# A change to a kernel

A Trainium2 kernel in raw Bass. Each change is traced through the code before it is run; then its result is given, and at the end why.

## The inputs

From the reference program:

~~~python
D_MODEL = 1024
BATCH = 1
SEQ = 256
DEPTH = 1
HEAD_DIM = 64
FOX_HEADS = 8
NSA_HEADS = 8
NSA_GROUPS = 2
NSA_HPG = NSA_HEADS // NSA_GROUPS
BRANCH_WIDTH = 512
N_BRANCH = 2
N_NSA_BRANCH = 3
ROPE_DIM = HEAD_DIM // 4
ROPE_THETA = 500000.0
Q_BLOCK = 128
CMP_LEN = 32
CMP_STRIDE = 16
CMP_HIDDEN = 2 * HEAD_DIM
SLC_LEN = 64
SLC_TOP = 16
WINDOW = 512
FORGET_BIAS_INIT = 4.0
FORCED_SCORE = 1e9
NEG_INF = -1e30
PEER_HEADS = 8
N_KEYS = 128
N_EXPERTS = N_KEYS * N_KEYS
PEER_QDIM = 256
PEER_TOPK = 16
PEER_CHUNK = 128
RMS_EPS = 1e-6
KV_WIDTH = NSA_GROUPS * HEAD_DIM
IN_SPLITS = (BRANCH_WIDTH, BRANCH_WIDTH, BRANCH_WIDTH, FOX_HEADS, BRANCH_WIDTH,
             KV_WIDTH, KV_WIDTH, KV_WIDTH, KV_WIDTH, KV_WIDTH, KV_WIDTH,
             NSA_HEADS * N_NSA_BRANCH, N_BRANCH * D_MODEL)
D_IN = sum(IN_SPLITS)
DELTA_HEAD_DIM = 128
DELTA_WIDTH = D_MODEL // 2
N_DELTA_HEADS = DELTA_WIDTH // DELTA_HEAD_DIM
SHORT_CONV = 5
CHUNK = 64
POOL_WINDOWS = (2, 4, 8, 16)
def setup_inputs(seed=0):
    out = dict(first_inputs(seed))
    for name, value in second_inputs(seed + 1).items():
        if name != "x":
            out[name + "_2"] = value
    return out
def setup_inputs(seed=0):
    import zlib
    import numpy as np
    out = dict(_drawn_inputs(seed))
    spreads = {}
    factors = {'norm_mix': 4.918,
     'fox_f_bias': 16.986,
     'nsa_cmp_pos': 7.747,
     'norm_ffn': 17.191,
     'norm_mix_w_2': 3.113,
     'head_norm_w_2': 5.809,
     'pool_scale_2': 4.03,
     'norm_ffn_w_2': 4.252,
     'norm_final_w_2': 8.081}
    for name, (base, spread) in spreads.items():
        noise = np.random.default_rng([zlib.crc32(name.encode()), seed]).standard_normal(out[name].shape)
        drawn = base * np.exp(spread * noise) if base else spread * noise
        out[name] = __import__('jax').numpy.asarray(drawn.astype(out[name].dtype))
    for name, factor in factors.items():
        out[name] = (out[name] * factor).astype(out[name].dtype)
    return out
~~~

## The kernel

This version passes the check below. Parts that the changes do not touch are left out, as marked.

~~~python
import concourse.bass as bass
from concourse import mybir
from contextlib import ExitStack
F32 = mybir.dt.float32
F32R = mybir.dt.float32r
U32 = mybir.dt.uint32
ALU = mybir.AluOpType
ACT = mybir.ActivationFunctionType
AX = mybir.AxisListType
P = 128
D = 1024
KB = D // P
S = 256
NT = S // P
HW = 1024
PW = 2048
BANK = 512
DH = 64
HEADS = 8
NCMP, CMP_LEN, CMP_STRIDE = 15, 32, 16
TOPK = 16
NKEYS = 128
NEXP, CAP = 16, 32
EPS = 1e-6
NEG = -1e30
SCALE = DH ** -0.5
RING1, RING2, RING3 = 4, 8, 16
# ... lines 28 to 34 left out
class Carve:
    def __init__(self, tile):
        self.tile, self.at = tile, 0
    def __call__(self, *shape):
        n = 1
        for x in shape:
            n *= x
        part = self.tile[:, self.at:self.at + n]
        self.at += n
        names = "abcd"[:len(shape)]
        if len(shape) > 1:
            part = part.rearrange(f"p ({' '.join(names)}) -> p {' '.join(names)}", **dict(zip(names, shape)))
        return part
# ... lines 48 to 53 left out
    def issue(self, sync, g, src, turn=0):
# ... lines 55 to 59 left out
def build_kernel(nc, A, out):
    ctx = ExitStack()
    with ctx:
        def sb(stack, name, shape, dt=F32):
            return stack.enter_context(nc.sbuf_tensor(name, shape, dt))
        stage_sems = []
        def lasting_sem(name):
            return ctx.enter_context(nc.semaphore(name))
# ... lines 68 to 75 left out
        ident = sb(ctx, "ident", [P, P])
# ... lines 77 to 79 left out
        ps = ctx.enter_context(nc.psum_tensor("ps", [P, 8, BANK], F32))
        arena = sb(ctx, "arena", [P, NKEYS * S])
# ... lines 82 to 88 left out
        def link(eng, name, s):
            old = links.get(name)
            links[name] = Link(eng, s, old.n if old else 0)
            return links[name]
        class T:
            pass
        T.nc, T.A, T.ctx, T.sb, T.sem, T.link, T.ps = nc, A, ctx, sb, sem, link, ps
        T.chain_act, T.chain_dve = chain_act, chain_dve
        T.ident, T.h, T.gains, T.ss = ident, h, gains, ss
        T.out, T.arena = out, arena
        T.ring1, T.ring2_sems, T.ring3_sems = ring1, ring2_sems, ring3_sems
        def stream1(g):
            return A["stream1"][g]
        T.stream1 = stream1
        def stream2(g):
            return A["stream2"][g]
        T.stream2 = stream2
# ... lines 106 to 119 left out
        T.hT_stack = ExitStack()
        T.hT = sb(T.hT_stack, "hT", [P, KB, S])
        T.split_stack = ExitStack()
# ... lines 123 to 127 left out
        T.hT = sb(ctx, "hT2", [P, KB, S])
# ... lines 129 to 131 left out
    T.parts = r("h_parts", (2, KB, S))
    T.w_parts = r("w_parts", (2, 2, HW))
def front(T, name, gain, ring, g0, groups, small, refill, xs=None):
    nc, ps, hT, h, ss = T.nc, T.ps, T.hT, T.h, T.ss
# ... lines 136 to 141 left out
    per = 2 if ring.slots == RING1 else 1
    n_split = sum(g[1] for g in groups if g[0] == "F")
    stack = ExitStack()
# ... lines 145 to 148 left out
        for mode, pieces, dst, func in groups:
# ... lines 150 to 162 left out
    with nc.Block() as block:
# ... lines 164 to 167 left out
        def _(act):
# ... lines 169 to 189 left out
            def body(group, p, n, i):
                mode, dst, func = group
# ... lines 192 to 201 left out
        def _(dve):
# ... lines 203 to 209 left out
            def split_low(u, i):
                dve.wait_ge(w_high, i * 8 + (u + 1))
                high, low = parts_of(u)
# ... lines 213 to 227 left out
        def _(pe):
# ... lines 229 to 239 left out
            def body(group, p, n, i):
                mode, bank = group[0], n % 4
                pe.wait_ge(bank_free, i * 4 + (KB + n - 3))
                for half in range(2):
# ... lines 244 to 256 left out
                    if per == 2:
                        ring.arrived(pe, g, i * 2)
                        w = raw(2 * n + half)
                        for t in range(NT):
                            at = t * S + half * P
# ... lines 262 to 278 left out
FQ, FK, NQ, KSL, KWN, KC, VC, MERGE = 0, 4, 8, 12, 14, 16, 17, 18
# ... lines 280 to 285 left out
def mixer1(T):
    nc, A, ps, sem = T.nc, T.A, T.ps, T.sem
    stack = ExitStack()
    sb = lambda name, shape: T.sb(stack, name, shape)
    h, hT, ident, ring = T.h, T.hT, T.ident, T.ring1
# ... lines 291 to 303 left out
    loads = [(small_w[:, :, :], "small_w"), (tables[:, :, :], "tables"), (tables_cmp[:, :, :], "tables_cmp"),
# ... lines 305 to 348 left out
    def gate_split_low(pool, u):
        pool.wait_ge(gate_high, u + 1)
        high, low = gate_parts(u)
# ... lines 352 to 364 left out
    def gate_keep(act, pair):
        act.wait_ge(gate_done, 2 * pair + 2)
        at = MERGE + 2 * pair
        nc.scalar.activation(proj[:, at:at + 2, :].rearrange("p b s -> p (b s)"), ps[:, 7, :], ACT.Copy).then_inc(gate_kept, 1)
    with nc.Block() as block:
# ... lines 370 to 378 left out
        def _(pe):
# ... lines 380 to 385 left out
            def compress(i):
# ... lines 387 to 389 left out
                for ll in range(8):
                    for grp in range(2):
                        lo, at = DH * grp, 64 * grp + 32 * (ll % 2)
# ... lines 393 to 415 left out
            for j in range(2):
                pe.wait_ge(hsum_ready, j + 1)
                for grp in range(2):
                    for par in range(2):
                        at = 64 * grp + 32 * par
# ... lines 421 to 507 left out
FOX, CMP, SLC, WIN = range(4)
def attention(T, stack, proj, vtok, gates, clog, kcmp, vcmp, causal, mask_cmp, sel8,
              gate_split_high, gate_split_low, gate_unit, gate_keep):
    nc, A, ps, sem = T.nc, T.A, T.ps, T.sem
# ... lines 512 to 531 left out
    with nc.Block() as block:
# ... lines 533 to 541 left out
        def _(pe):
# ... lines 543 to 545 left out
            def score(n):
# ... lines 547 to 550 left out
                rows = slice(t * P, (t + 1) * P)
                for hp in range(2):
                    pair = 2 * hg + hp
                    halves = [(par, slice(DH * par, DH * (par + 1)), 2 * pair + par, sc(n)[:, par, hp, 0:w]) for par in range(2)]
# ... lines 555 to 566 left out
            def transposes(n):
# ... lines 568 to 572 left out
                for q in range(4):
                    for b in range(blocks):
                        cols = slice(0, NCMP) if kind == CMP else slice(b * P, (b + 1) * P)
                        rows = NCMP if kind == CMP else P
                        at = ps[0:rows, 4 + q // 2, (q % 2) * S + b * P:(q % 2) * S + (b + 1) * P]
                        last = nc.tensor.transpose(at, lg[:, n % LB, q, cols], T.ident[:, :])
                last.then_inc(pt_ps, 1)
            def values(n):
# ... lines 581 to 587 left out
                rows = NCMP if kind == CMP else P
# ... lines 589 to 635 left out
        def _(act):
# ... lines 637 to 644 left out
            def evacuate(n):
# ... lines 646 to 649 left out
                rows, blocks = (NCMP, 1) if kind == CMP else (P, t + 1)
                src = ps[0:rows, 4:6, :].rearrange("p c (q b s) -> p (c q) b s", q=2, b=2)[:, :, 0:blocks, :]
# ... lines 652 to 674 left out
    h, ident = T.h, T.ident
    with nc.Block() as block:
# ... lines 677 to 681 left out
        def _(pe):
# ... lines 683 to 695 left out
            for c in range(8):
# ... lines 697 to 699 left out
                for t in range(NT):
                    at = t * S + (c % 2) * P
# ... lines 702 to 727 left out
def peer(T):
    nc, A, ps, sem, ring = T.nc, T.A, T.ps, T.sem, T.ring1
    h, hT, ident, ss = T.h, T.hT, T.ident, T.ss
    arena = T.arena
    stack = ExitStack()
# ... lines 733 to 751 left out
    spare = T.sb(stack, "peer_slot", [P, 2 * D])
# ... lines 753 to 770 left out
    with nc.Block() as block:
# ... lines 772 to 793 left out
        def _(pe):
# ... lines 795 to 817 left out
            def scores(hd):
# ... lines 819 to 821 left out
                for t in range(NT):
                    for c in range(2):
                        at = (2 * t + c) * NKEYS
# ... lines 825 to 897 left out
        def _(dve):
# ... lines 899 to 905 left out
            def split_low(u):
                dve.wait_ge(w_high, u + 1)
                high, low = parts_of(u)
# ... lines 909 to 935 left out
            def pairs(u):
# ... lines 937 to 952 left out
            def experts_of(u):
                full = [P, 2, TOPK, TOPK]
# ... lines 955 to 1022 left out
            for t in range(NT):
                nc.vector.tensor_tensor(h[:, t, :], h[:, t, :], ps[:, 4 + 2 * t:6 + 2 * t, :].rearrange("p b d -> p (b d)"),
                                        ALU.add).then_inc(peer_res, 1)
# ... lines 1026 to 1028 left out
def norm_tokens(T, name, sync_extra):
    nc, A, ps, sem, h, ss = T.nc, T.A, T.ps, T.sem, T.h, T.ss
    stack = ExitStack()
# ... lines 1032 to 1035 left out
    with nc.Block() as block:
# ... lines 1037 to 1048 left out
        def _(dve):
            link = T.link(dve, "dve", T.chain_dve)
            dve.wait_ge(squares, NT)
            nc.vector.tensor_scalar(ss[:, 2:4], ss[:, 0:2], 1.0 / D, EPS, ALU.mult, ALU.add).then_inc(mean, 1)
# ... lines 1053 to 1070 left out
DHEADS, DK, CH = 4, 128, 64
NU = NT * 2 * DHEADS
# ... lines 1073 to 1075 left out
LEVELS = 6
def second_block(T):
    nc, A, ps, sem = T.nc, T.A, T.ps, T.sem
    h, hT, ident = T.h, T.hT, T.ident
    ring = T.ring2 = Ring(T.arena[:, 0:RING2 * PW].rearrange("p (n c) -> p n c", n=RING2), RING2, *T.ring2_sems)
    high = T.arena[:, RING2 * PW:]
    T.expert_ring = ExpertRing(T.arena, *T.ring3_sems)
# ... lines 1083 to 1086 left out
    stack = ExitStack()
    sb = lambda name, *shape: T.sb(stack, name, [P, *shape])
    high_c = Carve(high)
    utok = high_c(2, NT, 256)
    pool_m = high_c(NT, 4, S)
    qkv = high_c(12, S)
    more = Carve(high[:, 8192:])
    vT = more(DHEADS, S)
    xs = more(NT, D)
# ... lines 1096 to 1102 stand in the diff
    ab_w = sb("ab_w", KB, 16)
    pool_w = sb("pool_w", 4, P)
    pool_scale = sb("pool_scale", 4)
    head_norm = sb("head_norm", 1)
# ... lines 1107 to 1113 stand in the diff
    c2 = sem("second_consts")
    def refill(sync):
        for dst, name in loads:
            sync.dma_start(dst, A[name]).then_inc(c2, 16)
        for g in range(RING2, G2_EXP):
            ring.issue(sync, g, T.stream2(g))
    def small(pe, done):
        pe.wait_ge(c2, 16 * len(loads))
        for t in range(NT):
# ... lines 1123 to 1132 left out
    T.low = T.sb(stack, "low", [P, 4 * PW])
# ... lines 1134 to 1140 left out
    qkT = qk_high(2, DHEADS, S)
    part = lambda i: (qkT[:, i, :, :], qkT[:, i, :, :], vT[:, :, :])[i] if i < 2 else vT[:, :, :]
    abr = sb("abr", 6, NT, 2, DHEADS)
    beta, g_ = abr[:, 4, :, :, :], abr[:, 5, :, :, :]
# ... lines 1145 to 1147 left out
    pool_ps, pool_sb, pool2_ps, g_in, g_exp, al_exp, a_in = (sem(f"pl_{n}") for n in ("ps", "sb", "ps2", "g_in", "g_exp", "al_exp", "a_in"))
    with nc.Block() as block:
        @block.scalar
        def _(act):
            link = T.link(act, "act", T.chain_act)
            for b in range(8):
                nc.scalar.activation(part(b // 4)[:, b % 4, :], qkv[:, b, :], ACT.Copy, scale=conv_w[:, b, 2:3]).then_inc(centre, 1)
# ... lines 1155 to 1159 left out
            nc.scalar.activation(abr[:, 0, :, :, :], ab[:, :, :, 0, :], ACT.Copy).then_inc(a_in, 1)
            nc.scalar.activation(beta, ab[:, :, :, 1, :], ACT.Sigmoid).then_inc(ab_in, 1)
# ... lines 1162 to 1171 left out
            nc.scalar.activation(a_log[:, :], a_log[:, :], ACT.Exp).then_inc(al_exp, 1)
# ... lines 1173 to 1175 left out
            for n, b in enumerate((2, 3, 0, 1)):
                act.wait_ge(kv_ps, n + 1)
                nc.scalar.activation(tok2[:, b // 2, b % 2, :, :], ps[:, 4 + b, :].rearrange("p (h d) -> p h d", h=DHEADS),
                                     ACT.Copy).then_inc(kv_sb, 1)
            act.wait_ge(pool_ps, 4)
            nc.scalar.activation(dp[:, :, :].rearrange("p g s -> p (g s)"), ps[:, 0:2, :].rearrange("p b c -> p (b c)"),
                                 ACT.Copy).then_inc(pool_sb, 1)
# ... lines 1183 to 1186 left out
        def _(dve):
# ... lines 1188 to 1203 left out
            nc.vector.tensor_tensor(abr[:, 0, :, :, :], abr[:, 0, :, :, :], dtb, ALU.add).then_inc(g_in, 1)
# ... lines 1205 to 1210 left out
            nc.vector.tensor_scalar(rs[:, :], ps[:, 0, 0:16], EPS, None, ALU.add).then_inc(ss_sb, 1)
# ... lines 1212 to 1214 left out
            for i in range(2):
                nc.vector.tensor_tensor(diag[:, 8 * i:8 * i + 8, :], ident[:, :].unsqueeze(1).broadcast_to([P, 8, P]),
                                        rs[:, 8 * i:8 * i + 8].unsqueeze(2).broadcast_to([P, 8, P]), ALU.mult).then_inc(diag_ready, 1)
# ... lines 1218 to 1228 left out
        def _(pe):
            for b in range(DHEADS):
                pe.wait_ge(taps_ready, b + 1)
                for n, tap in enumerate((2, 0, 1, 3, 4)):
                    off = tap - 2
                    lo, hi = max(0, -off), min(S, S - off)
                    at = (b % 2) * S
# ... lines 1236 to 1252 left out
            for b in (2, 3, 0, 1):
                if b == 0:
                    pe.wait_ge(kv_ready, 4)
                src = (qkT[:, 1, :, :], vT[:, :, :])[b // 2]
                for hd in range(DHEADS):
                    last = nc.tensor.transpose(ps[:, 4 + b, hd * P:(hd + 1) * P], src[:, hd, (b % 2) * P:(b % 2 + 1) * P], ident[:, :])
                last.then_inc(kv_ps, 1)
            for i in range(4):
                for t in range(NT):
                    last = nc.tensor.matmul(ps[:, i // 2, (i % 2) * S:(i % 2 + 1) * S], utok[:, i // 2, t, (i % 2) * P:(i % 2 + 1) * P],
                                            pool_m[:, t, i, :], start=(t == 0), stop=(t == NT - 1))
                last.then_inc(pool_ps, 1)
            pe.wait_ge(pool_sb, 1)
# ... lines 1266 to 1318 stand in the diff
        def _(pool):
# ... lines 1320 to 1372 stand in the diff
    with nc.Block() as block:
        @block.gpsimd
        def _(pool):
            for n in range(STEPS):
                lev, b = n // 4, n % 4
                if n >= 2:
# ... lines 1379 to 1385 stand in the diff
                    nc.gpsimd.tensor_tensor(grp(kdec, g), tok2[:, 0, g // 2, :, :],
                                            scal[:, 2, 4 * g:4 * g + 4].unsqueeze(2).broadcast_to([P, 4, P]), ALU.mult)
        @block.tensor
        def _(pe):
            def inner(n):
                lev, b = n // 4, n % 4
                pe.wait_ge(alt_ready, n + 1)
                if n >= 2:
                    if n - 2 < 4:
                        pe.wait_ge(x_done, xs_after(n - 2))
                    else:
                        pe.wait_ge(p_sb, n - 5)
# ... lines 1398 to 1405 stand in the diff
                if lev == 0:
                    return
                pe.wait_ge(p_sb, n - 3)
# ... lines 1409 to 1417 stand in the diff
                if n + 1 < STEPS:
                    inner(n + 1)
                outer(n)
        @block.scalar
        def _(act):
            for n in range(4, STEPS):
# ... lines 1424 to 1452 stand in the diff
    wu_ps, w_sb, u_sb, v_ps, v_sb, s_ps, s_sb, o_ps, o_sb, o_sum, on_sq, on_ps, on_ms, on_rt, on_r, o_ready = (sem(f"scan_{n}") for n in (
        "wu_ps", "w_sb", "u_sb", "v_ps", "v_sb", "s_ps", "s_sb", "o_ps", "o_sb", "o_sum", "on_sq", "on_ps", "on_ms", "on_rt", "on_r", "o_ready"))
    on_diag, on_bc = sem("scan_on_diag"), sem("scan_on_bc")
    orn = T.sb(stack, "orn", [P, 8])
    odiag = kb_[:, 0:8, :]
    steps = [(st, d) for st in range(4) for d in range(2)]
    def place(st, d):
        c = st if d == 0 else 3 - st
        t, lo = c // 2, CH * (c % 2)
        return c, (2 * t + d) * 4, slice(lo, lo + CH), t, c % 2
    with nc.Block() as block:
        @block.tensor
        def _(pe):
# ... lines 1466 to 1476 stand in the diff
                    pe.wait_ge(u_sb, b)
            pe.wait_ge(w_sb, 4)
            for st in range(4):
                both = [(2 * st + d, d, *place(st, d)) for d in range(2)]
                if st:
                    pe.wait_ge(s_sb, 2 * st)
                    for q in range(4):
                        for n, d, c, u0, cols, t, half in both:
# ... lines 1485 to 1487 left out
                pe.wait_ge(v_sb, 2 * st + 2)
                if st < 3:
                    for q in range(4):
                        for n, d, c, u0, cols, t, half in both:
                            last = nc.tensor.matmul(ps[:, 6 + d, q * P:(q + 1) * P], kdec[cols, u0 + q, :], vnew[cols, d, q, :], start=True, stop=True)
                            if q == 3:
                                last.then_inc(s_ps, 1)
                if st:
                    pe.wait_ge(o_sb, 2 * st)
                for q in range(4):
                    dst = [ps[:, 4 + d, q * CH:(q + 1) * CH] for d in range(2)]
                    if st:
# ... lines 1500 to 1506 stand in the diff
            for hd in range(DHEADS):
                for t in range(NT):
                    last = nc.tensor.matmul(ps[:, 0, hd * NT + t:hd * NT + t + 1], od[:, 1, hd, t * P:(t + 1) * P], ones[:, 0:1],
                                            start=True, stop=True)
            last.then_inc(on_ps, 1)
            for b in range(2):
                pe.wait_ge(on_diag, b + 1)
                nc.tensor.matmul(ps[:, 2 + b, :], ones[:, :], odiag[:, 4 * b:4 * b + 4, :].rearrange("p a c -> p (a c)"),
                                 start=True, stop=True).then_inc(on_bc, 1)
        @block.vector
        def _(dve):
# ... lines 1518 to 1524 stand in the diff
                for n, d, c, u0, cols, t, half in both:
                    if st:
                        dve.wait_ge(v_ps, n - 1)
                        dve.wait_ge(o_ps, n - 1)
                        nc.vector.tensor_tensor(vnew[cols, d, :, :], u_[cols, u0:u0 + 4, :], bank4(2 + d)[cols], ALU.subtract).then_inc(v_sb, 1)
                    else:
                        nc.vector.tensor_copy(vnew[cols, d, :, :], u_[cols, u0:u0 + 4, :]).then_inc(v_sb, 1)
                for n, d, c, u0, cols, t, half in both:
# ... lines 1533 to 1535 left out
                    if st == 0:
                        nc.vector.tensor_copy(state[:, d, :, :], bank4(6 + d)).then_inc(s_sb, 1)
# ... lines 1538 to 1549 left out
            nc.vector.tensor_scalar(orn[:, :], ps[:, 0, 0:8], 1.0 / DK, EPS, ALU.mult, ALU.add).then_inc(on_ms, 1)
            link(nc.vector.scalar_tensor_tensor(o, o, head_norm[:, 0:1], z[:, :, :], ALU.mult, ALU.mult))
            dve.wait_ge(on_rt, 1)
            link(nc.vector.reciprocal(orn[:, :], orn[:, :]))
            for b in range(2):
                nc.vector.tensor_tensor(odiag[:, 4 * b:4 * b + 4, :], ident[:, :].unsqueeze(1).broadcast_to([P, 4, P]),
                                        orn[:, 4 * b:4 * b + 4].unsqueeze(2).broadcast_to([P, 4, P]), ALU.mult).then_inc(on_diag, 1)
            for b in range(2):
                dve.wait_ge(on_bc, b + 1)
                nc.vector.tensor_tensor(oT[:, 2 * b:2 * b + 2, :], o[:, 2 * b:2 * b + 2, :], ps[:, 2 + b, :].rearrange("p (a s) -> p a s", a=2),
                                        ALU.mult).then_inc(o_ready, 1)
        @block.scalar
# ... lines 1562 to 1568 stand in the diff
                nc.scalar.activation(od[:, d, :, c * CH:(c + 1) * CH], ps[:, 4 + d, 0:S].rearrange("p (h s) -> p h s", h=4),
                                     ACT.Copy).then_inc(o_sb, 1)
            act.wait_ge(on_ms, 1)
            nc.scalar.activation(orn[:, :], orn[:, :], ACT.Sqrt).then_inc(on_rt, 1)
    res2 = sem("res2")
    with nc.Block() as block:
        @block.sync
        def _(sync):
            for i in range(RING2):
                sync.wait_ge(ring.used, G2_EXP - RING2 + i + 1)
# ... lines 1579 to 1590 left out
        def _(dve):
            for c in range(4):
                dve.wait_ge(ring.used, G2_OUT + c + 1)
                x = h[:, :, 256 * c:256 * (c + 1)]
                nc.vector.tensor_tensor(x, x, ps[:, c, :].rearrange("p (t c) -> p t c", t=NT), ALU.add).then_inc(res2, 1)
    stack.close()
    experts(T)
def experts(T):
    nc, A, ps, sem = T.nc, T.A, T.ps, T.sem
    h, hT, ident, ring = T.h, T.hT, T.ident, T.expert_ring
# ... lines 1601 to 1610 left out
    stack = ExitStack()
    sb = lambda name, *shape: T.sb(stack, name, [P, *shape])
    router_w, ones, iota_s, tokid = sb("router_w", KB, NEXP), sb("ones2", P), sb("iota_s", S), sb("tokid", NT)
    probs, st = sb("probs", NT, NEXP), sb("st", 3, NT)
# ... lines 1615 to 1618 left out
    cols = sb("cols", 2, NEXP)
    xe = sb("xe", KB, CAP)
    og = sb("og", S)
    loads = [(router_w[:, :, :], "router_w"), (ones[:, :], "ones"), (iota_s[:, :], "iota_s"), (tokid[:, :], "tokid")]
    c3 = sem("expert_consts")
    def refill(sync):
        for dst, name in loads:
            sync.dma_start(dst, A[name]).then_inc(c3, 16)
        for i in range(RING2, RING3):
            sync.dma_start(ring.piece(i), A["experts_in"][0, i // KB, i % KB]).then_inc(ring.loaded[i], 16)
    def small(pe, done):
        pe.wait_ge(c3, 16 * len(loads))
# ... lines 1631 to 1639 left out
    with nc.Block() as block:
        @block.vector
        def _(dve):
# ... lines 1643 to 1645 left out
            nc.vector.tensor_tensor(probs[:, :, :], lgt, st[:, 0, :].unsqueeze(2).broadcast_to([P, NT, NEXP]), ALU.subtract).then_inc(ex_sub, 1)
# ... lines 1647 to 1649 left out
            nc.vector.tensor_tensor(probs[:, :, :], probs[:, :, :], st[:, 2, :].unsqueeze(2).broadcast_to([P, NT, NEXP]), ALU.mult).then_inc(ex_p, 1)
# ... lines 1651 to 1663 left out
            nc.vector.tensor_tensor(diag[:, :, :], place_f[:, :].unsqueeze(1).broadcast_to([NEXP, NEXP, CAP]),
                                    ident[0:NEXP, 0:NEXP].unsqueeze(2).broadcast_to([NEXP, NEXP, CAP]), ALU.mult).then_inc(rep_ready, 1)
# ... lines 1666 to 1673 left out
        def _(act):
            act.wait_ge(ex_sub, 1)
            nc.scalar.activation(probs[:, :, :], probs[:, :, :], ACT.Exp).then_inc(ex_exp, 1)
            nc.scalar.activation(xs_parts[:, 0, :, :], xs[:, :, :], ACT.Copy).then_inc(xs_high, 1)
# ... lines 1678 to 1714 left out
    with nc.Block() as block:
        @block.sync
        def _(sync):
            def load(q, pair):
# ... lines 1719 to 1721 left out
                src = A["experts_in"][e, r // KB, r % KB] if r < 2 * KB else A["experts_down"][e, r - 2 * KB]
# ... lines 1723 to 1779 left out
        def _(act):
# ... lines 1781 to 1800 left out
            nc.scalar.activation(h[:, 1, :], gained, ACT.Copy, scale=ss[:, 3:4]).then_inc(o_normed[1], 1)
        @block.vector
        def _(dve):
# ... lines 1804 to 1815 left out
            for half in range(2):
                for t in range(NT):
                    cols_h = slice(half * BANK, (half + 1) * BANK)
                    dve.wait_ge(out_ps, 2 * half + t + 1)
                    nc.vector.tensor_tensor(h[:, t, cols_h], h[:, t, cols_h], ps[:, 2 * t + half, :], ALU.add).then_inc(h_ready, 1)
            dve.wait_ge(o_squares, 4)
            link(nc.vector.tensor_tensor(ss[:, 0:2], ssq[:, 0:2], ssq[:, 2:4], ALU.add))
            nc.vector.tensor_scalar(ss[:, 2:4], ss[:, 0:2], 1.0 / D, EPS, ALU.mult, ALU.add).then_inc(o_mean, 1)
# ... lines 1824 to 1837 left out
def host_arrays(inputs):
# ... lines 1839 to 1848 left out
    cols = lambda g: g.reshape(KB, P).T
# ... lines 1850 to 1855 left out
    parts, at = {}, 0
# ... lines 1857 to 1895 left out
    out["a_log"] = np.broadcast_to(np.concatenate([f["a_log_fwd_2"][0], f["a_log_bwd_2"][0]]), (P, 8))
    out["dt_bias"] = np.broadcast_to(np.concatenate([f["dt_bias_fwd_2"][0], f["dt_bias_bwd_2"][0]]), (P, 8))
    out["router_w"] = f["router_w_2"][0].reshape(KB, P, NEXP).transpose(1, 0, 2)
    out["experts_in"] = np.stack([f["expert_w_gate_2"][0].reshape(NEXP, KB, P, PW), f["expert_w_up_2"][0].reshape(NEXP, KB, P, PW)], axis=1)
    out["experts_down"] = (f["expert_w_down_2"][0].reshape(NEXP, 4, 4, P, 2, BANK).transpose(0, 4, 2, 3, 1, 5)
                           .reshape(NEXP, KB, P, PW))
    out["ones"] = np.ones((P, P), f32)
    out["iota_s"] = np.broadcast_to(np.arange(S, dtype=f32), (P, S))
# ... lines 1904 to 1918 stand in the diff
        lo = win // 2
        for t in range(S):
            a, b = max(t - lo, 0), min(t + win - lo, S)
            pm[a:b, n, t] = f32(1.0) / f32(b - a)
            pm[t, n, t] -= 1.0
    out["pool_m"] = pm.reshape(NT, P, 4, S).transpose(1, 0, 2, 3)
    def tables(positions):
        inv = np.power(f32(500000.0), -np.arange(0, 16, 2, dtype=f32) / f32(16))
# ... lines 1927 to 1932 left out
        return np.stack([cos, sin], axis=1)
# ... lines 1934 to 1943 left out
    end = np.arange(16) * CMP_STRIDE + CMP_LEN - 1
# ... lines 1945 to 1952 left out
def kernel(**inputs):
# ... lines 1954 to 1958 left out
    A = {name: nc.dram_tensor(f"in_{name}", a.shape, mybir.dt.from_np(a.dtype), kind="ExternalInput").ap()
# ... lines 1960 to 1964 left out
~~~

## The check

Each version is built for the chip and then run in the instruction-level simulator with its race detector on. The run must end, and the outputs must be finite and agree with the reference within bounds. A version can fail by a data race, a semaphore race, a deadlock, NaN or inf, wrong values, a read of memory that it has not written, or a refusal by the build. The simulator fills memory that was never written with NaN and refuses most reads of bytes that still belong to an earlier tile.

## Change 1, to the kernel above

~~~diff
--- before.py
+++ after.py
@@ -1096,7 +1096,8 @@
     dp = more(4, S)
     z = more(DHEADS, S)
     oT = more(KB, S)
-    masks = sb("masks", 2, LEVELS + 1, P)
+    masks = sb("masks", 2, LEVELS, CH)
+    inc, inc_own, decay_mask, eye_own = sb("inc", 2, P), sb("inc_own", 2, CH), sb("decay_mask", 2, CH), sb("eye_own", CH)
     same_chunk = sb("same_chunk", P)
     ones = sb("ones", P)
     conv_w = sb("conv_w", 12, 5)
@@ -1107,7 +1108,8 @@
     a_log = sb("a_log", 8)
     dt_bias = sb("dt_bias", 8)
     tok2 = sb("tok2", 2, NT, DHEADS, P)
-    loads = [(pool_m, "pool_m"), (masks[:, :, :, :], "masks"), (same_chunk[:, :], "same_chunk"), (ones[:, :], "ones"),
+    loads = [(pool_m, "pool_m"), (masks[:, :, :, :], "masks"), (inc[:, :, :], "inc"), (inc_own[:, :, :], "inc_own"),
+             (decay_mask[:, :, :], "decay_mask"), (eye_own[:, :], "eye_own"), (same_chunk[:, :], "same_chunk"), (ones[:, :], "ones"),
              (conv_w[:, :, :], "conv_w"), (ab_w[:, :, :], "ab_w"), (pool_w[:, :, :], "pool_w"),
              (pool_scale[:, :], "pool_scale"), (head_norm[:, :], "head_norm"), (a_log[:, :], "a_log"),
              (dt_bias[:, :], "dt_bias")]
@@ -1266,53 +1268,64 @@
             for i in range(4):
                 last = nc.tensor.matmul(ps[:, 2 + i // 2, (i % 2) * S:(i % 2 + 1) * S], pool_w[:, i, :], dp[:, i, :], start=True, stop=True)
             last.then_inc(pool2_ps, 1)
-    delta(T, stack, z, oT, masks, same_chunk, ones, head_norm, tok2, qkT, beta, g_)
-def delta(T, stack, z, oT, masks, same_chunk, ones, head_norm, tok2, qkT, beta, g_):
+    delta(T, stack, z, oT, masks, inc, inc_own, decay_mask, eye_own, same_chunk, ones, head_norm, tok2, qkT, beta, g_)
+def delta(T, stack, z, oT, masks, inc, inc_own, decay_mask, eye_own, same_chunk, ones, head_norm, tok2, qkT, beta, g_):
     nc, A, ps, sem = T.nc, T.A, T.ps, T.sem
     h, ident, ring = T.h, T.ident, T.ring2
     low_c = Carve(T.low[:, :])
     high_c = Carve(T.arena[:, RING2 * PW:])
     kb_, vb, kdec, qdec = (low_c(NU, P) for _ in range(4))
-    at, qkm, eg = (high_c(NU, P) for _ in range(3))
-    x_, xT = eg, high_c(NU, P)
-    gbc, bbc = kb_, vb
+    by_unit = lambda: high_c(2, NT, DHEADS, CH)
+    at, qkm, x_, xT = (by_unit() for _ in range(4))
+    eg_at = high_c.at
+    eg = high_c(2, 2, NT, DHEADS * CH)
+    src = Carve(T.low[:, :])
+    g_src, b_src = src(2, NT, DHEADS, CH), src(2, NT, DHEADS, CH)
     scal = T.sb(stack, "scal", [P, 6, NU])
     egl = T.sb(stack, "egl", [P, NT, 2, 2, DHEADS])
     grp = lambda x, b: x[:, 4 * b:4 * b + 4, :]
+    own = lambda x, b: x[:, b % 2, b // 2, :, :]
     bank4 = lambda b: ps[:, b, :].rearrange("p (h c) -> p h c", h=DHEADS)
-    inc = lambda d: masks[:, d, LEVELS, :]
-    names = ("bc_ready", "cum_ps", "scal_sb", "scal_exp", "row_ps", "eg_ready", "d2_in", "d2_ready", "brow_used", "kq_ps", "at_ready",
-             "egl_ready", "mats_ready")
-    bc_ready, cum_ps, scal_sb, scal_exp, row_ps, eg_ready, d2_in, d2_ready, brow_used, kq_ps, at_ready, egl_ready, mats_ready = (
+    bank_own = lambda b: ps[:, b, 0:DHEADS * CH].rearrange("p (h c) -> p h c", h=DHEADS)
+    halves = [slice(0, CH), slice(CH, P)]
+    side = lambda x, d: x[:, d, :, :, :].rearrange("p t h c -> p (t h c)")
+    names = ("src_ready", "cum_ps", "scal_sb", "scal_exp", "row_ps", "eg_ready", "d2_in", "d2_ready", "brow_ps", "kq_ps",
+             "egl_ready")
+    src_ready, cum_ps, scal_sb, scal_exp, row_ps, eg_ready, d2_in, d2_ready, brow_ps, kq_ps, egl_ready = (
         sem(f"dl_{n}") for n in names)
     all_units = lambda x: x.rearrange("p t d h -> p (t d h)")
     with nc.Block() as block:
         @block.vector
         def _(dve):
             link = T.link(dve, "dve", T.chain_dve)
-            nc.vector.tensor_copy(gbc, all_units(g_).unsqueeze(2).broadcast_to([P, NU, P])).then_inc(bc_ready, 1)
-            nc.vector.tensor_copy(bbc, all_units(beta).unsqueeze(2).broadcast_to([P, NU, P])).then_inc(bc_ready, 1)
+            full = [P, NT, DHEADS, CH]
+            for d in range(2):
+                nc.vector.tensor_tensor(g_src[:, d, :, :, :], g_[:, :, d, :].unsqueeze(3).broadcast_to(full),
+                                        inc_own[:, d, :].unsqueeze(1).unsqueeze(1).broadcast_to(full), ALU.mult).then_inc(src_ready, 1)
             dve.wait_ge(cum_ps, 1)
-            link(nc.vector.tensor_copy(scal[:, 0:2, :].rearrange("p a u -> p (a u)"), ps[:, 0, 0:2 * NU]))
+            link(nc.vector.tensor_copy(scal[:, 0:2, :].rearrange("p a u -> p (a u)"), ps[:, 6, 0:2 * NU]))
             nc.vector.tensor_tensor(scal[:, 2, :], scal[:, 1, :], scal[:, 0, :], ALU.subtract).then_inc(scal_sb, 1)
-            for b in range(4):
-                dve.wait_ge(row_ps, b + 1)
-                dve.wait_ge(eg_ready, b + 1)
-                for u in range(4 * b, 4 * b + 4):
-                    last = nc.vector.tensor_scalar(qkm[:, u, :], ps[:, b, (u % 4) * P:(u % 4 + 1) * P], scal[:, 0, u:u + 1], 0.0,
-                                                   ALU.subtract, ALU.min)
-                last.then_inc(d2_in, 1)
-            for b in range(4):
-                dve.wait_ge(d2_ready, b + 1)
-                dve.wait_ge(row_ps, 4 + b + 1)
-                nc.vector.tensor_tensor(grp(at, b), grp(qkm, b), bank4(4 + b), ALU.mult).then_inc(brow_used, 1)
-            dve.wait_ge(brow_used, 4)
-            for b in range(4):
-                dve.wait_ge(kq_ps, 2 * (b // 2) + 1)
-                nc.vector.tensor_tensor(grp(at, b), grp(at, b), bank4(b // 2), ALU.mult).then_inc(at_ready, 1)
-                dve.wait_ge(kq_ps, 2 * (b // 2) + 2)
-                link(nc.vector.tensor_tensor(grp(qkm, b), grp(qkm, b), bank4(2 + b // 2), ALU.mult))
-                nc.vector.tensor_tensor(grp(qkm, b), grp(qkm, b), inc(b % 2).unsqueeze(1).broadcast_to([P, 4, P]), ALU.mult)
+            for d in range(2):
+                nc.vector.tensor_tensor(b_src[:, d, :, :, :], beta[:, :, d, :].unsqueeze(3).broadcast_to(full),
+                                        eye_own[:, :].unsqueeze(1).unsqueeze(1).broadcast_to(full), ALU.mult).then_inc(src_ready, 1)
+            cum = scal[:, 0, :].rearrange("p (t d h) -> p t d h", t=NT, d=2)
+            for d in range(2):
+                dve.wait_ge(row_ps, d + 1)
+                link(nc.vector.tensor_tensor(qkm[:, d, :, :, :], ps[:, 4 + d, :].rearrange("p (t h c) -> p t h c", t=NT, h=DHEADS),
+                                             cum[:, :, d, :].unsqueeze(3).broadcast_to(full), ALU.subtract))
+                nc.vector.scalar_tensor_tensor(qkm[:, d, :, :, :], qkm[:, d, :, :, :], 0.0,
+                                               decay_mask[:, d, :].unsqueeze(1).unsqueeze(1).broadcast_to(full),
+                                               ALU.min, ALU.add).then_inc(d2_in, 1)
+            for d in range(2):
+                dve.wait_ge(d2_ready, d + 1)
+                dve.wait_ge(brow_ps, d + 1)
+                link(nc.vector.tensor_tensor(side(at, d), side(qkm, d), ps[:, 6 + d, :], ALU.mult))
+            dve.wait_ge(kq_ps, 1)
+            pairs = ps[:, 4:6, :].rearrange("p t (h a c) -> p t h a c", h=DHEADS, a=2)
+            for d in range(2):
+                for t in range(NT):
+                    nc.vector.tensor_tensor(at[:, d, t, :, :], at[:, d, t, :, :], pairs[:, t, :, 1, :], ALU.mult)
+                    nc.vector.tensor_tensor(qkm[:, d, t, :, :], qkm[:, d, t, :, :], pairs[:, t, :, 0, :], ALU.mult)
             dve.wait_ge(scal_exp, 2)
             link(nc.vector.tensor_tensor(scal[:, 3, :], scal[:, 4, :], all_units(beta), ALU.mult))
         @block.gpsimd
@@ -1320,53 +1333,55 @@
             pool.wait_ge(eg_ready, 4)
             for d in range(2):
                 for t in range(NT):
-                    u = (2 * t + d) * 4
                     col = 63 if d == 0 else 0
-                    ends = eg[:, u:u + 4, :].rearrange("p h (c s) -> p c h s", c=2)[:, :, :, col]
+                    ends = eg[:, :, d, t, :].rearrange("p c (h s) -> p c h s", h=DHEADS)[:, :, :, col]
                     last = nc.gpsimd.tensor_copy(egl[:, t, d, :, :], ends)
             last.then_inc(egl_ready, 1)
             for b in range(4):
-                nc.gpsimd.tensor_tensor(grp(qdec, b), qkT[:, 0, :, (b // 2) * P:(b // 2 + 1) * P], grp(eg, b), ALU.mult)
+                rows = eg[:, :, b % 2, b // 2, :].rearrange("p c (h s) -> p h c s", h=DHEADS)
+                cols = slice((b // 2) * P, (b // 2 + 1) * P)
+                nc.gpsimd.tensor_tensor(grp(qdec, b).rearrange("p h (c s) -> p h c s", c=2),
+                                        qkT[:, 0, :, cols].rearrange("p h (c s) -> p h c s", c=2), rows, ALU.mult)
         @block.scalar
         def _(act):
-            for b in range(4):
-                act.wait_ge(row_ps, b + 1)
-                nc.scalar.activation(grp(eg, b), bank4(b), ACT.Exp).then_inc(eg_ready, 1)
+            for d in range(2):
+                act.wait_ge(d2_in, d + 1)
+                nc.scalar.activation(side(qkm, d), side(qkm, d), ACT.Exp).then_inc(d2_ready, 1)
+            for n in range(4):
+                act.wait_ge(row_ps, 2 + n + 1)
+                nc.scalar.activation(eg[:, n // 2, n % 2, :, :].rearrange("p t s -> p (t s)"), ps[:, n, :], ACT.Exp).then_inc(eg_ready, 1)
             act.wait_ge(scal_sb, 1)
             nc.scalar.activation(scal[:, 2, :], scal[:, 2, :], ACT.Exp).then_inc(scal_exp, 1)
             nc.scalar.activation(scal[:, 4, :], scal[:, 0, :], ACT.Exp).then_inc(scal_exp, 1)
-            for b in range(4):
-                act.wait_ge(d2_in, b + 1)
-                nc.scalar.activation(grp(qkm, b), grp(qkm, b), ACT.Exp).then_inc(d2_ready, 1)
         @block.tensor
         def _(pe):
             for t in range(NT):
                 for d in range(2):
                     u = (2 * t + d) * 4
-                    nc.tensor.matmul(ps[:, 0, u:u + 4], inc(d), g_[:, t, d, :], start=True, stop=True)
-            nc.tensor.matmul(ps[:, 0, NU:2 * NU], same_chunk[:, :], all_units(g_), start=True, stop=True).then_inc(cum_ps, 1)
-            pe.wait_ge(bc_ready, 2)
+                    nc.tensor.matmul(ps[:, 6, u:u + 4], inc[:, d, :], g_[:, t, d, :], start=True, stop=True)
+            nc.tensor.matmul(ps[:, 6, NU:2 * NU], same_chunk[:, :], all_units(g_), start=True, stop=True).then_inc(cum_ps, 1)
+            for d in range(2):
+                pe.wait_ge(src_ready, d + 1)
+                nc.tensor.matmul(ps[:, 4 + d, :], same_chunk[:, :], side(g_src, d), start=True, stop=True).then_inc(row_ps, 1)
+            for d in range(2):
+                for ch, rows in enumerate(halves):
+                    nc.tensor.matmul(ps[:, 2 * ch + d, :], ones[rows, :], side(g_src, d)[rows], start=True, stop=True).then_inc(row_ps, 1)
             pe.wait_ge(scal_sb, 1)
-            for b in range(4):
-                for u in range(4 * b, 4 * b + 4):
-                    last = nc.tensor.matmul(ps[:, b, (u % 4) * P:(u % 4 + 1) * P], gbc[:, u, :], inc(b % 2), start=True, stop=True)
-                last.then_inc(row_ps, 1)
-            for b in range(4):
-                for u in range(4 * b, 4 * b + 4):
-                    last = nc.tensor.matmul(ps[:, 4 + b, (u % 4) * P:(u % 4 + 1) * P], bbc[:, u, :], ident[:, :], start=True, stop=True)
-                last.then_inc(row_ps, 1)
-            pe.wait_ge(d2_in, 4)
+            for d in range(2):
+                pe.wait_ge(src_ready, 2 + d + 1)
+                nc.tensor.matmul(ps[:, 6 + d, :], same_chunk[:, :], side(b_src, d), start=True, stop=True).then_inc(brow_ps, 1)
+            pe.wait_ge(d2_in, 2)
             for t in range(NT):
-                for c in range(2):
-                    for hd in range(DHEADS):
-                        cols = slice(t * P, (t + 1) * P)
-                        last = nc.tensor.matmul(ps[:, 2 * c + t, hd * P:(hd + 1) * P], qkT[:, 1, hd, cols], qkT[:, 1 - c, hd, cols],
-                                                start=True, stop=True)
-                    last.then_inc(kq_ps, 1)
+                for hd in range(DHEADS):
+                    for ch, rows in enumerate(halves):
+                        cols = slice(t * P + ch * CH, t * P + (ch + 1) * CH)
+                        last = nc.tensor.matmul(ps[rows, 4 + t, hd * P:(hd + 1) * P].rearrange("p (a c) -> p a c", a=2), qkT[:, 1, hd, cols],
+                                                qkT[:, 0:2, hd, cols], start=True, stop=True)
+            last.then_inc(kq_ps, 1)
     spare = T.arena[:, RING2 * PW + 8192 + 1024:]
-    low_tri, low_p = (spare[:, 1024 * i:1024 * (i + 1)].rearrange("p (a d) -> p a d", a=8) for i in range(2))
-    alt = lambda n: low_tri[:, 4 * (n % 2):4 * (n % 2) + 4, :]
-    pb = lambda n: low_p[:, 4 * (n % 2):4 * (n % 2) + 4, :]
+    low_tri, low_p = (spare[:, 512 * i:512 * (i + 1)].rearrange("p (a h c) -> p a h c", a=2, h=DHEADS) for i in range(2))
+    alt = lambda n: low_tri[:, n % 2, :, :]
+    pb = lambda n: low_p[:, n % 2, :, :]
     alt_ready, p_ps, p_sb, xx_ps, x_done = (sem(f"inv_{n}") for n in ("alt", "p_ps", "p_sb", "xx_ps", "x_done"))
     STEPS = 4 * LEVELS
     xs_after = lambda n: 2 * (n + 1) - max(0, n + 5 - STEPS)
@@ -1379,7 +1394,7 @@
                     pool.wait_ge(p_ps, n - 1)
                 if 2 <= n < 6:
                     pool.wait_ge(x_done, xs_after(n - 2))
-                nc.gpsimd.tensor_tensor(alt(n), grp(at, b), masks[:, b % 2, lev, :].unsqueeze(1).broadcast_to([P, 4, P]),
+                nc.gpsimd.tensor_tensor(alt(n), own(at, b), masks[:, b % 2, lev, :].unsqueeze(1).broadcast_to([P, 4, CH]),
                                         ALU.mult).then_inc(alt_ready, 1)
                 if 12 <= n < 16:
                     g = n - 12
@@ -1398,8 +1413,9 @@
                 if lev:
                     pe.wait_ge(x_done, xs_after(n - 4))
                 for q in range(4):
-                    rhs = grp(x_, b)[:, q, :] if lev else ident[:, :]
-                    last = nc.tensor.matmul(ps[:, n % 2, q * P:(q + 1) * P], alt(n)[:, q, :], rhs, start=True, stop=True)
+                    for rows in halves:
+                        rhs = own(x_, b)[rows, q, :] if lev else eye_own[rows, :]
+                        last = nc.tensor.matmul(ps[rows, n % 2, q * CH:(q + 1) * CH], alt(n)[rows, q, :], rhs, start=True, stop=True)
                 last.then_inc(p_ps, 1)
             def outer(n):
                 lev, b = n // 4, n % 4
@@ -1409,9 +1425,13 @@
                 if n - 2 >= 4:
                     pe.wait_ge(x_done, xs_after(n - 2))
                 for q in range(4 if lev < LEVELS - 1 else 0):
-                    last = nc.tensor.matmul(ps[:, 2 + 2 * (n % 2), q * P:(q + 1) * P], grp(xT, b)[:, q, :], pb(n)[:, q, :], start=True, stop=True)
+                    for rows in halves:
+                        last = nc.tensor.matmul(ps[rows, 2 + 2 * (n % 2), q * CH:(q + 1) * CH], own(xT, b)[rows, q, :], pb(n)[rows, q, :],
+                                                start=True, stop=True)
                 for q in range(4):
-                    last = nc.tensor.matmul(ps[:, 3 + 2 * (n % 2), q * P:(q + 1) * P], pb(n)[:, q, :], grp(xT, b)[:, q, :], start=True, stop=True)
+                    for rows in halves:
+                        last = nc.tensor.matmul(ps[rows, 3 + 2 * (n % 2), q * CH:(q + 1) * CH], pb(n)[rows, q, :], own(xT, b)[rows, q, :],
+                                                start=True, stop=True)
                 last.then_inc(xx_ps, 1)
             inner(0)
             for n in range(STEPS):
@@ -1424,29 +1444,30 @@
                 act.wait_ge(p_ps, n + 1)
                 if n >= 6:
                     act.wait_ge(xx_ps, n - 5)
-                nc.scalar.activation(pb(n), bank4(n % 2), ACT.Copy).then_inc(p_sb, 1)
+                nc.scalar.activation(pb(n), bank_own(n % 2), ACT.Copy).then_inc(p_sb, 1)
         @block.vector
         def _(dve):
-            eye = ident[:, :].unsqueeze(1).broadcast_to([P, 4, P])
+            eye = eye_own[:, :].unsqueeze(1).broadcast_to([P, 4, CH])
             for n in range(STEPS):
                 lev, b = n // 4, n % 4
                 if lev == 0:
                     dve.wait_ge(p_ps, n + 1)
-                    nc.vector.tensor_tensor(grp(x_, b), eye, bank4(n % 2), ALU.subtract).then_inc(x_done, 1)
+                    nc.vector.tensor_tensor(own(x_, b), eye, bank_own(n % 2), ALU.subtract).then_inc(x_done, 1)
                     dve.wait_ge(alt_ready, n + 1)
-                    nc.vector.tensor_tensor(grp(xT, b), eye, alt(n), ALU.subtract).then_inc(x_done, 1)
+                    nc.vector.tensor_tensor(own(xT, b), eye, alt(n), ALU.subtract).then_inc(x_done, 1)
                 else:
                     dve.wait_ge(xx_ps, n - 3)
                     dve.wait_ge(x_done, xs_after(n - 4))
                     if lev < LEVELS - 1:
-                        nc.vector.tensor_tensor(grp(x_, b), grp(x_, b), bank4(2 + 2 * (n % 2)), ALU.subtract).then_inc(x_done, 1)
-                    nc.vector.tensor_tensor(grp(xT, b), grp(xT, b), bank4(3 + 2 * (n % 2)), ALU.subtract).then_inc(x_done, 1)
+                        nc.vector.tensor_tensor(own(x_, b), own(x_, b), bank_own(2 + 2 * (n % 2)), ALU.subtract).then_inc(x_done, 1)
+                    nc.vector.tensor_tensor(own(xT, b), own(xT, b), bank_own(3 + 2 * (n % 2)), ALU.subtract).then_inc(x_done, 1)
                 if 8 <= n < 16:
                     g = n % 4
                     dst, src, by = ((kb_, tok2[:, 0], scal[:, 3, :]), (vb, tok2[:, 1], all_units(beta)))[n // 4 - 2]
                     nc.vector.tensor_tensor(grp(dst, g), src[:, g // 2, :, :],
                                             by[:, 4 * g:4 * g + 4].unsqueeze(2).broadcast_to([P, 4, P]), ALU.mult)
-    wT, u_ = at, x_
+    later = Carve(T.arena[:, RING2 * PW + eg_at:])
+    wT, u_ = later(NU, P), later(NU, P)
     vnew = tok2[:, 0, :, :, :]
     state = tok2[:, 1, :, :, :]
     od = Carve(T.arena[:, RING2 * PW + 8192:])(2, DHEADS, S)
@@ -1466,11 +1487,15 @@
             for b in range(4):
                 for q in range(4):
                     u = 4 * b + q
-                    last = nc.tensor.matmul(ps[:, 2 * (b % 2), q * P:(q + 1) * P], kb_[:, u, :], xT[:, u, :], start=True, stop=True)
+                    for ch, rows in enumerate(halves):
+                        last = nc.tensor.matmul(ps[:, 3 * (b % 2) + ch, q * CH:(q + 1) * CH], kb_[rows, u, :], own(xT, b)[rows, q, :],
+                                                start=True, stop=True)
                 last.then_inc(wu_ps, 1)
                 for q in range(4):
                     u = 4 * b + q
-                    last = nc.tensor.matmul(ps[:, 2 * (b % 2) + 1, q * P:(q + 1) * P], xT[:, u, :], vb[:, u, :], start=True, stop=True)
+                    for rows in halves:
+                        last = nc.tensor.matmul(ps[rows, 3 * (b % 2) + 2, q * P:(q + 1) * P], own(xT, b)[rows, q, :], vb[rows, u, :],
+                                                start=True, stop=True)
                 last.then_inc(wu_ps, 1)
                 if b >= 1:
                     pe.wait_ge(w_sb, b)
@@ -1500,7 +1525,7 @@
                         for n, d, c, u0, cols, t, half in both:
                             nc.tensor.matmul(dst[d], state[:, d, q, :], qdec[:, u0 + q, cols], start=True, stop=False)
                     for n, d, c, u0, cols, t, half in both:
-                        last = nc.tensor.matmul(dst[d], vnew[cols, d, q, :], qkm[cols, u0 + q, cols], start=(st == 0), stop=True)
+                        last = nc.tensor.matmul(dst[d], vnew[cols, d, q, :], qkm[cols, d, t, q, :], start=(st == 0), stop=True)
                         if q == 3:
                             last.then_inc(o_ps, 1)
             pe.wait_ge(on_sq, 1)
@@ -1518,7 +1543,7 @@
             link = T.link(dve, "dve", T.chain_dve)
             for b in range(4):
                 dve.wait_ge(wu_ps, 2 * b + 2)
-                nc.vector.tensor_copy(grp(u_, b), bank4(2 * (b % 2) + 1)).then_inc(u_sb, 1)
+                nc.vector.tensor_copy(grp(u_, b), bank4(3 * (b % 2) + 2)).then_inc(u_sb, 1)
             dve.wait_ge(u_sb, 4)
             for st in range(4):
                 both = [(2 * st + d, d, *place(st, d)) for d in range(2)]
@@ -1562,7 +1587,8 @@
         def _(act):
             for b in range(4):
                 act.wait_ge(wu_ps, 2 * b + 1)
-                nc.scalar.activation(grp(wT, b), bank4(2 * (b % 2)), ACT.Copy).then_inc(w_sb, 1)
+                both = ps[:, 3 * (b % 2):3 * (b % 2) + 2, 0:DHEADS * CH].rearrange("p a (h c) -> p h a c", h=DHEADS)
+                nc.scalar.activation(grp(wT, b).rearrange("p h (a c) -> p h a c", a=2), both, ACT.Copy).then_inc(w_sb, 1)
             for n, (st, d) in enumerate(steps):
                 c, u0, cols, t, half = place(st, d)
                 act.wait_ge(o_ps, n + 1)
@@ -1904,15 +1930,20 @@
     out["tokid"] = np.arange(S, dtype=f32).reshape(NT, P).T
     i = np.arange(P)
     chunk = i[:, None] // CH == i[None, :] // CH
-    masks = np.zeros((P, 2, LEVELS + 1, P), f32)
+    own = i[:, None] // CH * CH + np.arange(CH)[None, :]
+    narrow = lambda m: np.take_along_axis(m.astype(f32), own, axis=1)
+    masks = np.zeros((P, 2, LEVELS, CH), f32)
     for lev in range(LEVELS):
         b = 1 << lev
         pair = i[:, None] // (2 * b) == i[None, :] // (2 * b)
         m = pair & ((i[:, None] // b) % 2 == 0) & ((i[None, :] // b) % 2 == 1)
-        masks[:, 0, lev], masks[:, 1, lev] = m, m.T
-    masks[:, 0, LEVELS] = chunk & (i[:, None] <= i[None, :])
-    masks[:, 1, LEVELS] = chunk & (i[:, None] >= i[None, :])
+        masks[:, 0, lev], masks[:, 1, lev] = narrow(m), narrow(m.T)
     out["masks"] = masks
+    inc = np.stack([chunk & (i[:, None] <= i[None, :]), chunk & (i[:, None] >= i[None, :])], axis=1)
+    out["inc"] = inc
+    out["inc_own"] = np.stack([narrow(inc[:, d]) for d in range(2)], axis=1)
+    out["decay_mask"] = np.where(out["inc_own"] > 0, 0.0, NEG)
+    out["eye_own"] = narrow(np.eye(P))
     out["same_chunk"] = chunk.astype(f32)
     pm = np.zeros((S, 4, S), f32)
     for n, win in enumerate((2, 4, 8, 16)):
~~~

### Trace

1. Hunks in order.
 - Constants: `masks` shrinks to `[P,2,6,64]`; `inc`, `inc_own`, `decay_mask`, `eye_own` are new SBUF tensors.
 - `loads`: four more entries on `c2`.
 - `delta` set-up and first block: `at`, `qkm`, `x_`, `xT` become `[P,2,2,4,64]`; `eg` becomes `[P,2,2,2,256]`; `g_src`/`b_src` lie in `T.low`; semaphores `src_ready`, `row_ps`, `brow_ps`, `kq_ps`; banks 0 to 7.
 - `alt`/`pb`: 64 columns wide.
 - Inverse block: half-array matmuls into banks 0 to 5.
 - `wT`, `u_`: carved at `eg_at`.
 - Scan: w in banks 3*(b%2)+ch, u in 3*(b%2)+2; `qkm` indexed by d, t, q.
 - Host arrays for the new names.

2. Space. `masks` had 2*7*128 = 1792 floats per partition; the new set has 768+256+128+128+64 = 1344, so it falls. In the high arena `at`, `qkm`, `x_`, `xT` take 0 to 4096 and `eg` 4096 to 6144. `later` puts `wT` at 4096 to 6144 and `u_` at 6144 to 8192, below `vT` at 8192. `eg` is read only in the first block, so `wT` may replace it. `low_tri` and `low_p` take 1024 floats from 9216, inside the old `xs`. No overlap is seen; the place of `qk_high` is left out.

3. Who writes the new constants before use? Each stands in `loads`, and `pe.wait_ge(c2, 16 * len(loads))` counts all of them before `delta`'s block begins. On the host, `out["inc"]` is bool and `out["decay_mask"]` is float64; whether the end of `host_arrays` casts everything is left out, so this stays open.

4. First block, DVE start. `g_src[:, d]` is g times `inc_own`, shapes `[P,2,4,64]`, then `src_ready` 1, 2. PE waits `src_ready, d + 1` before each `ps[:, 4 + d, :]` matmul. `T.low` bytes 0 to 2048 belong later to `kb_`, first written in the next block. Closed.

5. Bank 6. PE writes the cumulative sums there, `cum_ps` 1; DVE copies them out through `link`, then raises `scal_sb`. PE issues `ps[:, 6 + d, :]` only after `pe.wait_ge(scal_sb, 1)`. The line closes the reuse.

6. The `row_ps` count, run by hand. The first loop gives
 - d=0: bank 4, `row_ps` 1
 - d=1: bank 5, `row_ps` 2.
 The second is `for d in range(2): for ch, rows in enumerate(halves):` with target `ps[:, 2 * ch + d, :]`:
 - d=0, ch=0: bank 0, `row_ps` 3
 - d=0, ch=1: bank 2, `row_ps` 4
 - d=1, ch=0: bank 1, `row_ps` 5
 - d=1, ch=1: bank 3, `row_ps` 6.

7. The reader is ACT: `for n in range(4): act.wait_ge(row_ps, 2 + n + 1)` and then `ps[:, n, :]`.
 - n=0: waits 3, reads bank 0, written at 3.
 - n=1: waits 4, reads bank 1, written at 5.
 - n=2: waits 5, reads bank 2, written at 4.
 - n=3: waits 6, reads bank 3, written at 6.
 Does n=1 start before bank 1 is known to be written? The count 4 says only that banks 4, 5, 0 and 2 are done. The matmul into bank 1 may be in flight or not issued.

8. Does another wait of ACT cover it? Earlier ACT has `act.wait_ge(d2_in, d + 1)`, up to 2. DVE raises `d2_in` after `row_ps, d + 1`, at most 2, and after `cum_ps`; neither covers the fifth increment. The `Exp` on `qkm` adds nothing from PE. DVE's `brow_ps` wait, which would follow the fifth in PE's order, comes after `d2_in` and feeds nothing that ACT waits on before n=1. So the read of bank 1 and the matmul's write are unordered. The Trainium skill's PSUM page says that a TensorE write and a ScalarE read of one bank and quadrant at once raise a collision, with nothing arbitrating. In time PE probably runs ahead, because it needs no wait between these matmuls, so the values might come out right; the order is still not enforced.

9. The decay and `kq` part. `decay_mask` adds -1e30 outside the triangle, and `Exp` gives 0, finite. `kq` writes banks 4 and 5 after `d2_in` 2, when DVE has read both. Its output `[64,2,64]` holds q in a=0 and k in a=1; `pairs[:, t, :, 1, :]` feeds `at` and 0 feeds `qkm`. That agrees. `at` has its `link` before the second multiply.

10. `egl` and `qdec` on Pool wait `eg_ready` 4 and read only SBUF: `eg[:, :, d, t, :]` split as `(h s)`, matching the t-h-c order of `g_src`. Column 63 or 0 is the chunk's end. Closed.

11. Inverse block. Halves use row tile 0 with output partitions 0 to 63 and row tile 64 with 64 to 127, in one bank. These are different row tiles in one bank, but different quadrants; the skill's measured collision is for one bank × quadrant, although its quoted guide words the row-tile rule by bank. Waits are unchanged, and the narrow masks keep the strict triangle, so the values follow.

12. Scan. w for b=0 fills banks 0 and 1, u bank 2; b=1 fills 3, 4 and 5; b=2 reuses 0 to 2 after `w_sb` 1 and `u_sb` 1. K=64 halves of w go to separate banks, so row tiles do not share one. At st=0, bank 4 and 5 writes follow `w_sb` 4, and `v_sb` 2, which follows `u_sb` 4. ACT reads the two w banks as `[P,4,2,64]`, matching its output. Closed.

13. Weighing. The certain fault is step 7: ACT at n=1 reads bank 1 at `row_ps` 4 while its writer raises 5. The race detector finds that pair unordered whatever the timing. The uncast host arrays of step 3 are possible, would be a build refusal, and rest on unseen lines. Wrong values would be only a late consequence. The forecast is a data race on PSUM bank 1 between TensorE and ScalarE.

Verdict before the run: it fails with a data race (chance of passing: 4 in 100).

### Result

The version was refused by the build.

~~~text
AssertionError: scalar_tensor_tensor: in1 lowers to [[128, 128], [0, 2], [0, 4], [1, 64]], which has 3 free dimensions of more than one element; the compiler back end takes at most two besides the partition dimension (contiguous dimensions merge: slice or rearrange the operand so that they do, or issue one scalar_tensor_tensor per outer index) (the compiler back end: "ScalarTensorTensor instruction requires 2D or 3D inputs")
  line 129, in build_kernel: second_block(T)
  line 1271, in second_block: delta(T, stack, z, oT, masks, inc, inc_own, decay_mask, eye_own, same_chunk, ones, head_norm, tok2, qkT, beta, g_)
  line 1298, in delta: @block.vector
  line 1316, in _: nc.vector.scalar_tensor_tensor(qkm[:, d, :, :, :], qkm[:, d, :, :, :], 0.0,
~~~

## Trying a fix

The message says that in1 of the `scalar_tensor_tensor` lowers to partition step 128 and three free dimensions: step 0 count 2, step 0 count 4, step 1 count 64. These are `decay_mask[:, d, :]` with two `unsqueeze(1)` and `broadcast_to(full)`; at most two are taken. The change introduced this operand. The `tensor_tensor` calls with similar operands before it were accepted, and the printed `scalar_tensor_tensor` of the scan has no such operand. A repair needs one broadcast dimension of 8: t and h of `qkm[:, d]` lie next to each other, so they merge without moving data, which keeps one instruction per d. Separately, step 7 stands: PE writes bank 1 at `row_ps` 5, ACT reads it at 4. Putting `ch` outermost makes the order 0, 1, 2, 3.

~~~diff
--- before.py
+++ after.py
@@ -1314,6 +1314,7 @@
                 link(nc.vector.tensor_tensor(qkm[:, d, :, :, :], ps[:, 4 + d, :].rearrange("p (t h c) -> p t h c", t=NT, h=DHEADS),
                                              cum[:, :, d, :].unsqueeze(3).broadcast_to(full), ALU.subtract))
-                nc.vector.scalar_tensor_tensor(qkm[:, d, :, :, :], qkm[:, d, :, :, :], 0.0,
-                                               decay_mask[:, d, :].unsqueeze(1).unsqueeze(1).broadcast_to(full),
+                merged = qkm[:, d, :, :, :].rearrange("p t h c -> p (t h) c")
+                nc.vector.scalar_tensor_tensor(merged, merged, 0.0,
+                                               decay_mask[:, d, :].unsqueeze(1).broadcast_to([P, NT * DHEADS, CH]),
                                                ALU.min, ALU.add).then_inc(d2_in, 1)
             for d in range(2):
@@ -1364,6 +1365,6 @@
                 pe.wait_ge(src_ready, d + 1)
                 nc.tensor.matmul(ps[:, 4 + d, :], same_chunk[:, :], side(g_src, d), start=True, stop=True).then_inc(row_ps, 1)
-            for d in range(2):
-                for ch, rows in enumerate(halves):
+            for ch, rows in enumerate(halves):
+                for d in range(2):
                     nc.tensor.matmul(ps[:, 2 * ch + d, :], ones[rows, :], side(g_src, d)[rows], start=True, stop=True).then_inc(row_ps, 1)
             pe.wait_ge(scal_sb, 1)
~~~

The mask now has free dimensions 8 and 64, and each element of `qkm` still meets the same mask column. The four matmuls raise `row_ps` 3 to 6 in bank order, so ACT's count n + 3 names its own bank; both `g_src` halves are already waited for. No tensor or semaphore total changes. The remaining risk is another operand limit or fault later in the rewritten block, hidden by the refusal. A pass is more likely than not. Chance of passing: 77 in 100.

The patched version passed the check.

The run confirms that the patched version builds and passes the simulator with its race detector; it was not run on a chip. The patch cures the refusal and keeps the change whole: the mask is still fused into one `scalar_tensor_tensor` per d. A single broadcast dimension of 8 is one repair and not the only one: the message also names one `scalar_tensor_tensor` per outer index. The loop hunk rests on the counts, and neither hunk adds a wait.

## Why change 1 failed

How many dimensions an operand may have depends on the instruction. By the message, the compiler back end takes at most two free dimensions of more than one element for `scalar_tensor_tensor`, and contiguous ones merge. The `tensor_tensor` calls on `inc_own` and `eye_own` keep three and build.

Before the change the `min` stood in a `tensor_scalar`, which has no second tensor input, and the triangle was applied by a separate `tensor_tensor` with one broadcast dimension.

On a chip. The build refuses this version, so no program exists and nothing reaches a chip.

The trace in hindsight. No step counted the operand's dimensions. Step 9 took up `decay_mask`, but asked only whether `Exp` of -1e30 ends finite. The printed `full`, the two `unsqueeze(1)` calls and the instruction's name gave the shape beforehand; the limit itself is known here from the message.

Step 13 ranked the race first, although a refusal by the build comes before any run. The race of steps 7 and 8 agrees with the code, but no run showed it, because the failing version never built. The patched version does not have it: PE now fills the banks in the order in which ACT reads them.

Step 3's open cast stands unchanged in the patched version, so it did not stop that one. Step 4 wrote "bytes 0 to 2048" of `T.low`; `g_src` and `b_src` together are 2048 floats, 8192 bytes, per partition.

To carry over. When a change adds a `scalar_tensor_tensor` or alters an input of one, broadcast or not, write out each tensor input's step and count pairs and count the free dimensions that do not merge: this build took at most two, and did not merge two adjacent step-0 dimensions.
